# A change to a kernel

A Trainium2 kernel in raw Bass. Each change is traced through the code before it is run; then its result is given, and at the end why.

## The inputs

From the reference program:

~~~python
D_MODEL = 1024
BATCH = 1
SEQ = 1024
DEPTH = 1
DEC_BATCH = 1
DEC_SEQ = 1024
PAST_LEN = 128
N_HEADS_A = 8
HEAD_DIM_A = 64
DILATED_CONFIGS = ((128, 1), (512, 4), (2048, 16))
N_HEADS_B = 8
Q_LORA_RANK = 256
KV_LORA_RANK = 128
QK_NOPE_DIM = 64
QK_ROPE_DIM = 32
V_HEAD_DIM = 64
WIDTH_A = N_HEADS_A * HEAD_DIM_A
WIDTH_B = N_HEADS_B * V_HEAD_DIM
MIX_WIDTH = WIDTH_A + WIDTH_B
IN_PROJ_WIDTH = 3 * WIDTH_A + Q_LORA_RANK + KV_LORA_RANK + QK_ROPE_DIM
D_FF = 2816
CONV_WIDTH = 3
ROPE_THETA = 10000.0
EPS = 1e-6
Q_BLOCK = 128
NEG = -1e30
kernel_name = "hymba_dilated_mla_convffn_encoder"
_drawn_inputs = setup_inputs
def setup_inputs(seed: int = 0) -> dict:
    key = jax.random.key(seed)
    ks = jax.random.split(key, 20)
    f32 = jnp.float32
    def w(k, shape, fan_in):
        return jax.random.normal(k, shape, f32) * (fan_in ** -0.5)
    def gain(k, shape):
        return 1.0 + 0.1 * jax.random.normal(k, shape, f32)
    return {
        "x_prompt": jax.random.normal(ks[0], (BATCH, SEQ, D_MODEL), f32),
        "x_sample": jax.random.normal(ks[1], (DEC_BATCH, DEC_SEQ, D_MODEL), f32),
        "g_attn": gain(ks[2], (DEPTH, D_MODEL)),
        "w_in": w(ks[3], (DEPTH, D_MODEL, IN_PROJ_WIDTH), D_MODEL),
        "g_q_lora": gain(ks[4], (DEPTH, Q_LORA_RANK)),
        "w_uq": w(ks[5], (DEPTH, Q_LORA_RANK, N_HEADS_B * (QK_NOPE_DIM + QK_ROPE_DIM)), Q_LORA_RANK),
        "g_kv_lora": gain(ks[6], (DEPTH, KV_LORA_RANK)),
        "w_ukv": w(ks[7], (DEPTH, KV_LORA_RANK, N_HEADS_B * (QK_NOPE_DIM + V_HEAD_DIM)), KV_LORA_RANK),
        "g_out_a": gain(ks[8], (DEPTH, WIDTH_A)),
        "g_out_b": gain(ks[9], (DEPTH, WIDTH_B)),
        "w_o": w(ks[10], (DEPTH, MIX_WIDTH, D_MODEL), MIX_WIDTH),
        "g_ffn": gain(ks[11], (DEPTH, D_MODEL)),
        "w_up": w(ks[12], (DEPTH, D_MODEL, 2 * D_FF), D_MODEL),
        "w_conv": w(ks[13], (DEPTH, CONV_WIDTH, 2 * D_FF), CONV_WIDTH),
        "b_conv": 0.02 * jax.random.normal(ks[14], (DEPTH, 2 * D_FF), f32),
        "w_down": w(ks[15], (DEPTH, D_FF, D_MODEL), D_FF),
        "g_final": gain(ks[16], (D_MODEL,)),
    }
def setup_inputs(seed=0):
    import zlib
    import numpy as np
    out = dict(_drawn_inputs(seed))
    spreads = {}
    factors = {'b_conv': 5.052}
    for name, (base, spread) in spreads.items():
        noise = np.random.default_rng([zlib.crc32(name.encode()), seed]).standard_normal(out[name].shape)
        drawn = base * np.exp(spread * noise) if base else spread * noise
        out[name] = __import__('jax').numpy.asarray(drawn.astype(out[name].dtype))
    for name, factor in factors.items():
        out[name] = (out[name] * factor).astype(out[name].dtype)
    return out
~~~

## The kernel

This version passes the check below. Parts that the changes do not touch are left out, as marked.

~~~python
from contextlib import ExitStack
import concourse.bass as bass
from concourse import mybir
ALU = mybir.AluOpType
ACT = mybir.ActivationFunctionType
AXX = mybir.AxisListType.X
F32 = mybir.dt.float32
F32R = mybir.dt.float32r
BF16 = mybir.dt.bfloat16
P = 128
N_SEQ = 2
S = 1024
# ... lines 13 to 15 left out
HEADS = 8
HA = 64
ROT = 32
HB = HA + ROT
WA = HEADS * HA
RQ, RKV = 256, 128
RC = RQ + RKV
F = 2816
NCH = F // (2 * P)
COL = 256
# ... lines 26 to 28 left out
SCALE_A = float(HA) ** -0.5
# ... lines 30 to 42 left out
BLOCKS = V0 + NT
SLOTS = 6
SLOT_SEQ = BLOCKS // SLOTS * 16
ROPES = 2 + 2 * U_QK
C_LAST = 5
OPS_A, OPS_B = 8, 4
# ... lines 49 to 59 stand in the diff
            return nc.alloc_sbuf_tensor_at(name, shape, dt, offset=BASE + int(offset_kb * 1024))
        def scratch(name, shape):
            return nc.dram_tensor(name, shape, F32, kind="Internal").ap()
        def sem(name):
            return ctx.enter_context(nc.semaphore(name))
# ... lines 65 to 71 stand in the diff
        sd = place("sd", [P, 32], F32, 2.875)
        rs = place("rs", [P, 32], F32, 3.0)
        mx = place("mx", [P, 4], F32, 3.125)
# ... lines 75 to 80 stand in the diff
        wc_lo = place("wc_lo", [P, NK, COL + KV_COLS], F32R, R_Q + 13)
        W_AT = (R_Q, R_Q + 16, R_O, R_Q)
        w_hi = [place(f"w_hi{u}", [P, NK, COL], F32R, W_AT[u]) for u in range(U_QK)]
        w_lo = [place(f"w_lo{u}", [P, NK, COL], F32R, W_AT[u] + 8) for u in range(U_QK)]
        wv_hi = place("wv_hi", [P, NK, WA], F32R, R_Q + 16)
        wv_lo = place("wv_lo", [P, NK, WA], F32R, R_O)
# ... lines 87 to 97 left out
        at_hi = place("at_hi", [P, NK, S], F32R, R_X)
        at_lo = place("at_lo", [P, NK, S], F32R, R_X + 32)
# ... lines 100 to 104 left out
        NUQ, NUKV = HEADS * HB, HEADS * 2 * HA
# ... lines 106 to 116 left out
        d_qn = scratch("d_qn", (2, HEADS * HA, S))
        d_qr = scratch("d_qr", (2, 2, HEADS * 16, S))
        d_kn = scratch("d_kn", (2, HEADS * HA, S))
# ... lines 120 to 125 left out
        ot = place("ot", [P, 2 * P], F32, R_X + 30)
        prob = [place(f"prob{i}", [P, S], F32, R_X + 8 + 4 * i) for i in range(2)]
# ... lines 128 to 132 left out
        v2_b = [place(f"v2b{i}", [P, NT, P], F32R, R_X + 4 * i) for i in range(2)]
# ... lines 134 to 136 left out
        wo_hi = [place(f"wo_hi{i}", [P, NK, COL], F32R, R_X + 32 + 16 * i) for i in range(2)]
        wo_lo = [place(f"wo_lo{i}", [P, NK, COL], F32R, R_X + 40 + 16 * i) for i in range(2)]
        wost = place("wost", [P, NK, COL], F32, R_REST)
        gout = place("gout", [P, D], F32, R_REST + 8)
        xn = [place(f"xn{i}", [P, D], F32, R_X + 16 + 4 * i) for i in range(2)]
        gffn = place("gffn", [P, D], F32, R_X + 24)
        junk2 = place("junk2", [P, D], BF16, R_X + 28)
        wu_hi = [place(f"wu_hi{b}", [P, NK, P], F32R, R_X + 8 * b) for b in range(4)]
        wu_lo = [place(f"wu_lo{b}", [P, NK, P], F32R, R_X + 8 * b + 4) for b in range(4)]
        wd_hi = [place(f"wd_hi{f}", [P, D], F32R, R_X + 32 + 8 * f) for f in range(2)]
        wd_lo = [place(f"wd_lo{f}", [P, D], F32R, R_X + 36 + 8 * f) for f in range(2)]
        h_hi = [place(f"h_hi{f}", [P, S], F32R, R_X + 48 + 8 * f) for f in range(2)]
        h_lo = [place(f"h_lo{f}", [P, S], F32R, R_X + 52 + 8 * f) for f in range(2)]
# ... lines 150 to 154 left out
        pair = [ctx.enter_context(nc.psum_tensor(f"pair{i}", [P, 2 * 512], F32)) for i in range(4)]
        def bank(i):
            return pair[i // 2][:, 512 * (i % 2):512 * (i % 2) + 512]
        s_phase, s_passed = sem("phase_ended"), sem("wait_passed")
        s_idn, s_const, s_eps = sem("identity_landed"), sem("constants_landed"), sem("eps_set")
        s_x = [sem(f"x_tile_landed{i}") for i in range(2)]
        s_inw, s_gin, s_wst, s_whi, s_wlo = sem("input_tables_landed"), sem("input_gain_landed"), sem("w_unit_landed"), sem("w_hi_split"), sem("w_lo_split")
        s_ss, s_std, s_rs, s_xn = sem("squares_summed"), sem("rms_ready"), sem("rrms_ready"), sem("tile_normalised")
        s_tr, s_ahi, s_alo = sem("tile_transposed"), sem("act_hi_split"), sem("act_lo_split")
        s_mm, s_eva, s_evd = sem("unit_product_ready"), sem("unit_evicted_by_act"), sem("unit_evicted_by_dve")
        s_css, s_cstd, s_crs, s_cn = sem("c_squares"), sem("c_rms"), sem("c_rrms"), sem("c_normalised")
        s_ctr, s_chi, s_clo, s_rot = sem("c_transposed"), sem("c_hi_split"), sem("c_lo_split"), sem("rotary_products")
        s_tab = sem("rotary_tables_landed")
        s_bw, s_bwh, s_bwl = sem("b_weights_landed"), sem("b_weights_hi"), sem("b_weights_lo")
        s_blk, s_bhi, s_blo = sem("block_product_ready"), sem("block_hi_in_slot"), sem("block_lo_in_slot")
        s_rm, s_rr = sem("block_rotary_products"), sem("block_rotated")
        s_sl = [sem(f"slot_written_out{i}") for i in range(SLOTS)]
        s_logc = sem("log_count_landed")
        s_opa = [sem(f"a_operands_landed{i}") for i in range(2)]
        s_opb = [sem(f"b_operands_landed{i}") for i in range(2)]
        s_va = [sem(f"a_values_landed{i}") for i in range(2)]
        s_vb = [sem(f"b_values_landed{i}") for i in range(2)]
# ... lines 177 to 183 stand in the diff
        s_cw = [sem(f"conv_taps_landed{b}") for b in range(4)]
        s_uhi, s_ulo = sem("mlp_w_hi_split"), sem("mlp_w_lo_split")
        s_up, s_ci, s_c0, s_cv = sem("up_ready"), sem("conv_middle"), sem("conv_left"), sem("conv_done")
        s_sg, s_h, s_hhi, s_hlo = sem("gate_silu"), sem("hidden_ready"), sem("hidden_hi"), sem("hidden_lo")
        s_dn, s_ya = sem("down_ready"), sem("down_added")
        s_uph, s_cih, s_th = sem("last_up_half_ready"), sem("conv_half_middle"), sem("conv_half_step")
        s_hp, s_hhip, s_hlop = sem("hidden_part_ready"), sem("hidden_part_hi"), sem("hidden_part_lo")
        s_warm, s_whp = sem("table_loaded"), sem("w_hi_half_split")
        s_gf, s_out = sem("final_gain_landed"), sem("output_written")
        block = ctx.enter_context(nc.Block())
# ... lines 194 to 205 left out
        @block.sync
        def _(sp):
            def begin(s, ph):
                await_(sp, s_phase, s * (PHASES * ENGINES) + (ph * ENGINES + ONE))
            w_in_v = w_in.rearrange("(k p) n -> p k n", p=P)
            w_o_v = w_o.rearrange("(k p) n -> p k n", p=P)
            w_up_v = w_up.rearrange("(k p) n -> p k n", p=P)
            x_v = x_seqs.rearrange("(t p) n -> t p n", p=P)
            out_v = out.rearrange("(t p) n -> t p n", p=P)
            def load_first(row):
                sp.dma_start(xt[0][:], x_v[row]).then_inc(s_x[0], 16)
                sp.dma_start(gin[:], g_attn.partition_broadcast(P)).then_inc(s_gin, 16)
            def load_input_weights(row):
                sp.dma_start(wst[:], w_in_v[:, :, 3 * WA:3 * WA + RQ]).then_inc(s_wst, 16)
                sp.dma_start(xt[1][:], x_v[row + 1]).then_inc(s_x[1], 16)
# ... lines 221 to 227 stand in the diff
                await_(sp, s_out, s * (16 * NT) + ONE)
                sp.dma_start(glora[:, 0:RQ], g_q.partition_broadcast(P)).then_inc(s_inw, 16)
                sp.dma_start(glora[:, RQ:RC], g_kv.partition_broadcast(P)).then_inc(s_inw, 16)
                def load_unit(u):
                    await_(sp, s_wlo, s * U_ALL + u)
                    sp.dma_start(wst[:], w_in_v[:, :, (u - U_C) * COL:(u - U_C + 1) * COL]).then_inc(s_wst, 16)
# ... lines 234 to 244 left out
                for table, values in ((cos_tb, cos_bt), (sin_tb, sin_bt), (cos_ta, cos_at), (sin_ta, sin_at)):
                    sp.dma_start(table[:], values).then_inc(s_tab, 16)
                def blocks_written(n):
                    for i in range(n - SLOTS, n):
                        await_(sp, s_sl[i % SLOTS], s * SLOT_SEQ + 16 * (i // SLOTS + 1) + ONE)
                def load_a(h):
                    e, rows = h % 2, slice(h * 32, (h + 1) * 32)
                    for a in range(2):
                        for r in range(2):
                            to = slice(a * HA + r * 32, a * HA + (r + 1) * 32)
# ... lines 255 to 257 left out
                def load_b(h):
                    e, nope = h % 2, slice(h * HA, (h + 1) * HA)
                    sp.dma_start(qb[e][0:HA].bitcast(F32), d_qn[:, nope, :].rearrange("a p n -> p a n")).then_inc(s_opb[e], 16)
                    sp.dma_start(kb[e][0:HA].bitcast(F32), d_kn[:, nope, :].rearrange("a p n -> p a n")).then_inc(s_opb[e], 16)
                    for r in range(2):
                        to = slice(HA + r * 16, HA + (r + 1) * 16)
                        sp.dma_start(qb[e][to].bitcast(F32),
                                     d_qr[:, r, h * 16:(h + 1) * 16, :].rearrange("a p n -> p a n")).then_inc(s_opb[e], 16)
                def load_shared_keys(e):
                    sp.dma_start(kb[e][HA:HB].bitcast(F32), d_kr.rearrange("a p n -> p a n")).then_inc(s_opb[e], 16)
# ... lines 268 to 311 left out
                with sp.Fori(2, U_O) as j:
                    await_(sp, s_wlo, s * U_ALL + j + U_IN)
                    sp.dma_start(wost[:], w_o_v[:, :, bass.ds(j * COL, COL)]).then_inc(s_wst, 16)
                def slot_free(u):
                    await_(sp, s_ulo, s * (6 * NCH) + u - 2)
                def load_up(b, c, slot):
                    col = (b % 2) * F + (b // 2) * P
                    sp.dma_start(ust[slot][:].rearrange("p (k n) -> p k n", k=NK),
                                 w_up_v[:, :, bass.ds(c * (2 * P) + col, P)]).then_inc(s_ust[slot], 16)
                def load_taps(b, c):
                    sp.dma_start(cw[b][:], conv_wb[:, bass.ds(c * 16 + 4 * b, 4)]).then_inc(s_cw[b], 16)
                def load_down(f, c, slot):
                    sp.dma_start(ust[slot][:], w_down[bass.ds(c * (2 * P) + f * P, P), :]).then_inc(s_ust[slot], 16)
# ... lines 325 to 333 left out
                sp.dma_start(gfin[:], g_final.partition_broadcast(P)).then_inc(s_gf, 16)
                with sp.Fori(0, NCH - 1) as c:
# ... lines 336 to 350 left out
                for t in range(NT):
                    await_(sp, s_xn, s * (4 * NT) + 3 * NT + t + 1)
                    sp.dma_start(out_v[s * NT + t], x1[:, t, :]).then_inc(s_out, 16)
                end(sp)
            sp.wait_ge(s_out, N_SEQ * 16 * NT + ONE)
            for t in range(2):
# ... lines 357 to 362 stand in the diff
                n = len(passes)
                for i, (lhs, rhs) in enumerate(passes):
                    mm = pe.matmul(dst, lhs, rhs, start=(i == 0), stop=(i == n - 1))
                return mm
            def transpose_tile(src, dst):
                for k in range(NK):
                    tr = pe.transpose(dst[:, k * P:(k + 1) * P], src[:, k * P:(k + 1) * P], idn[:])
                tr.then_inc(s_tr, 1)
            def unit(t, whi, wlo, n, dst, at_hi, at_lo):
                tok = slice(t * P, (t + 1) * P)
# ... lines 373 to 378 left out
            with pe.Fori(0, N_SEQ) as s:
                def c_transposed(tc):
# ... lines 381 to 383 left out
                    for k in range(3):
                        tr = pe.transpose(bank(6)[:, k * P:(k + 1) * P], cr[tc % 2][:, k * P:(k + 1) * P], idn[:])
                    tr.then_inc(s_ctr, 1)
                pe.wait_ge(s_ya, s * (NCH * NT) + YA_CREDIT)
# ... lines 388 to 392 left out
                for t in range(NT):
# ... lines 394 to 398 left out
                    if t == 0:
                        for u, c in enumerate((slice(0, COL), slice(COL, COL + KV_COLS))):
                            pe.wait_ge(s_wlo, s * U_ALL + u + 1)
                            passes = []
                            for k in range(NK):
                                tok = slice(0, P)
                                passes += [(at_hi[:, k, tok], wc_hi[:, k, c]), (at_hi[:, k, tok], wc_lo[:, k, c]),
                                           (at_lo[:, k, tok], wc_hi[:, k, c])]
                            mm = product(bank(0)[:, c], passes)
                            if u == 0:
                                next_x(1)
                        mm.then_inc(s_mm, 1)
                    else:
                        unit(t, wc_hi, wc_lo, COL + KV_COLS, bank(t % 4), at_hi, at_lo)
# ... lines 413 to 416 left out
                def lora_block(i, hi, lo, chunks, ch, tok, stationary_weights=True):
# ... lines 418 to 424 left out
                    product(bank((i + 4) % SLOTS), passes).then_inc(s_blk, 1)
# ... lines 426 to 428 left out
                for hf in range(2):
                    i, tok = hf * B_HALF, slice(hf * HALF, (hf + 1) * HALF)
                    pe.wait_ge(s_clo, s * NT + (4 if hf == 0 else NT))
                    for r in range(2):
                        lora_block(i + r, *uq, slice(WA + r * P, WA + (r + 1) * P), tok)
                    if hf == 0:
                        pe.wait_ge(s_eva, s * NT + NT)
                    for j in range(4):
                        if hf == 0 and 2 + j == C_LAST:
                            c_transposed(NT - 1)
                        lora_block(i + 2 + j, *uq, slice(j * P, (j + 1) * P), tok)
                    for j in range(4):
                        lora_block(i + 6 + j, *ukv, slice(j * P, (j + 1) * P), tok)
                    in_slot(i + 10 - SLOTS + 1)
                    for t in range(4):
                        tr = pe.transpose(bank((i + 10 + 4) % SLOTS)[0:ROT, t * P:(t + 1) * P], krot[:, 4 * hf + t, :], idn[:])
                    tr.then_inc(s_blk, 1)
                    for t in range(4):
                        at = (4 * hf + t) * P
                        lora_block(i + 11 + t, *ukv, slice(WA, 2 * WA), slice(at, at + P), False)
                for u in range(U_QK):
                    pe.wait_ge(s_wlo, s * U_ALL + U_C + u + 1)
                    for hf in range(2):
                        g, tok = 2 * u + hf, slice(hf * HALF, (hf + 1) * HALF)
                        in_slot(B_BLOCKS - 4 if g == 0 else B_BLOCKS if g == 1 else B_BLOCKS + 2 * (g - 1))
                        for r in range(2):
                            ch = slice(r * P, (r + 1) * P)
# ... lines 456 to 460 left out
                pe.wait_ge(s_wlo, s * U_ALL + U_IN)
                for t in range(NT):
                    tok = slice(t * P, (t + 1) * P)
                    in_slot(V0 + t - 3 if t >= 4 else B_BLOCKS)
                    passes = []
                    for k in range(NK):
# ... lines 467 to 473 stand in the diff
                def passes_b(e, q, k):
                    return [(qb[e][0:HB, 0, q], kb[e][0:HB, 0, k]), (qb[e][0:HB, 0, q], kb[e][0:HB, 1, k]),
                            (qb[e][0:HB, 1, q], kb[e][0:HB, 0, k])]
                def operands_a(e, h):
                    pe.wait_ge(s_opa[e], (s * (HEADS // 2) + h + 1) * (16 * OPS_A))
                def operands_b(e, h):
# ... lines 480 to 482 left out
                def scores(mixer, e, t):
                    q = slice(t * P, (t + 1) * P)
                    for half in range(2):
                        k = slice(half * 512, half * 512 + 512)
                        mm = product(pair[t % 2][:, k], mixer[0](e, q, k))
                    mm.then_inc(s_sc, 1)
                def pv(mixer, e, n, h, g, half):
                    if half != 1:
                        pe.wait_ge(s_ptlo, n * 16 + 4 * g + 4 + LO_CREDIT)
                        if g == 0:
                            pe.wait_ge(mixer[3][e], (s * (HEADS // 2) + h + 1) * 16)
                        pe.wait_ge(s_ot, n * 4 + (g + ONE))
                    keys = range(NT) if half is None else range(half * NT // 2, (half + 1) * NT // 2)
                    v2 = mixer[1]
                    for k in keys:
                        pe.matmul(bank(6)[:, 0:2 * P], v2[e][:, k, :], pt_hi[g % 2][:, k, :],
                                  start=(k == 0), stop=False)
                        mm = pe.matmul(bank(6)[:, 0:2 * P], v2[e][:, k, :], pt_lo[g % 2][:, k, :],
                                       start=False, stop=(k == NT - 1))
                    if half != 0:
                        mm.then_inc(s_pv, 1)
                def osum(n, g):
# ... lines 505 to 513 stand in the diff
                        pe.wait_ge(s_ptlo, n * 16 + 2 * t + hb - 1 + LO_CREDIT)
                        for k in range(4):
                            c = (4 * hb + k) * P
                            tr = pe.transpose(bank(4 + hb)[:, k * P:(k + 1) * P], prob[t % 2][:, c:c + P], idn[:])
                        tr.then_inc(s_pt, 1)
                    if t + 3 < NT or nxt:
                        pe.wait_ge(s_pr, n * 8 + t + 2)
# ... lines 521 to 526 left out
                def body(mixer, nxt, e, n, h, h_next):
                    for off, t, a in BODY:
# ... lines 529 to 532 left out
                        if a is not None and (a < 3 or nxt):
                            osum(n, a)
# ... lines 535 to 552 left out
                with pe.Fori(0, HEADS // 2 - 1) as j:
# ... lines 554 to 557 left out
                with pe.Fori(0, HEADS // 2 - 1) as j:
# ... lines 559 to 562 left out
                osum(b0 + (HEADS - 1), 3)
                end(pe)
                def up_half(b, half):
                    tok = slice(half * H, half * H + H)
# ... lines 567 to 571 left out
                def up(b, c, first, last=False):
# ... lines 573 to 580 left out
                    mm = up_half(b, 0)
                    if b == 3 and last:
                        mm.then_inc(s_uph, 1)
# ... lines 584 to 589 left out
                def wo_input(t):
                    pe.wait_ge(s_xn, s * (4 * NT) + NT + t + 1)
                    if t == 1:
                        pe.wait_ge(s_mid, s * (8 * HEADS) + (8 * HEADS + ONE))
# ... lines 594 to 597 left out
                for u in range(U_O):
                    pe.wait_ge(s_wlo, s * U_ALL + U_IN + u + 1)
                    for t in range(NT):
# ... lines 601 to 604 left out
                        pe.wait_ge(s_evd, s * EV_SEQ + u * NT + t - 3 + EV_CREDIT)
                        unit(t, wo_hi[u % 2], wo_lo[u % 2], COL, bank(t % 4), at2_hi, at2_lo)
# ... lines 607 to 611 left out
                pe.wait_ge(s_evd, s * EV_SEQ + U_O * NT - 2 + EV_CREDIT)
# ... lines 613 to 618 left out
                def down(c, tail):
# ... lines 620 to 623 left out
                    for t in range(NT):
                        if t == (PART // P if tail else 0):
                            pe.wait_ge(s_hlo, (s * NCH + c) * 2 + (2 + ONE))
                        tok = slice(t * P, (t + 1) * P)
                        pe.wait_ge(s_ya, (s * NCH + c) * NT + t - 1 + YA_CREDIT)
                        for half in range(2):
                            col = slice(half * 512, half * 512 + 512)
                            passes = []
                            for f in range(2):
                                passes += [(h_hi[f][:, tok], wd_hi[f][:, col]), (h_hi[f][:, tok], wd_lo[f][:, col]),
                                           (h_lo[f][:, tok], wd_hi[f][:, col])]
                            mm = product(pair[2 + t % 2][:, col], passes)
                        mm.then_inc(s_dn, 1)
# ... lines 637 to 643 left out
                with pe.Fori(1, NCH - 1) as c:
# ... lines 645 to 648 left out
        @block.scalar
        def _(act):
            def squares(src, n_cols, junk_buf, col, done, j0=0):
                act.activation(junk_buf[:, j0:j0 + n_cols], src, ACT.Square, accum_out=ss[:, col:col + 1]).then_inc(done, 1)
            def rms(col, n, n_cols, done, inc=True):
                op = act.activation(sd[:, col:col + n], ss[:, col:col + n], ACT.Sqrt, bias=eps[:, 0:1], scale=1.0 / n_cols)
# ... lines 655 to 674 left out
            with act.Fori(0, N_SEQ) as s:
# ... lines 676 to 681 left out
                def c_hi(tc):
                    act.wait_ge(s_ctr, s * NT + tc + 1)
                    act.copy(ct_hi[:, :, tc * P:(tc + 1) * P],
                             bank(6)[:, 0:3 * P].rearrange("p (k n) -> p k n", k=3)).then_inc(s_chi, 1)
                act_hi(0, pair[2], tb, at_hi)
                w_split(1, wst[:, :, 0:KV_COLS], wc_hi[:, :, COL:COL + KV_COLS])
                act.wait_ge(s_out, s * (16 * NT) + ONE)
                for t in range(NT):
# ... lines 690 to 697 left out
                    act.copy(c[:], bank(t % 4)[:, 0:RC + ROT]).then_inc(s_eva, 1)
# ... lines 699 to 709 left out
                def write_out(i):
                    if i < B_BLOCKS:
                        hf, j = i // B_HALF, i % B_HALF
                        tok = slice(hf * HALF, (hf + 1) * HALF)
# ... lines 714 to 736 left out
                def slot_free(i):
                    if i > 1:
                        write_out(i - 2)
                    act.wait_ge(s_sl[i % SLOTS], s * SLOT_SEQ + (16 * (i // SLOTS) + ONE))
# ... lines 741 to 744 left out
                def values_hi(i, src):
                    slot_free(i)
                    act.wait_ge(s_blk, s * BLOCKS + i + 1)
                    act.copy(v_parts(i)[:, :, 0:HA], src.rearrange("p (h x) -> p h x", x=HA)).then_inc(s_bhi, 1)
# ... lines 749 to 753 left out
                for hf in range(2):
                    i = hf * B_HALF
                    rotary_hi(i, hf, -SCALE_B)
                    for j in range(8):
                        block_hi(i + 2 + j, bank((i + 2 + j + 4) % SLOTS), -SCALE_B if j < 4 else 1.0)
                        if hf == 0 and 2 + j == C_LAST - 1:
                            c_hi(NT - 1)
                    block_hi(i + 10, bank((i + 10 + 4) % SLOTS), 1.0, ROT)
                    for t in range(4):
                        values_hi(i + 11 + t, bank((i + 11 + t + 4) % SLOTS))
# ... lines 764 to 774 left out
                for t in range(NT):
                    values_hi(V0 + t, bank(t % 4))
# ... lines 777 to 784 left out
                def evict(n, g):
                    act.wait_ge(s_pv, n * 4 + g + 1)
                    act.copy(ot[:], bank(6)[:, 0:2 * P]).then_inc(s_ot, 1)
                def step(n, t):
                    for hb in range(2):
                        act.wait_ge(s_pt, n * 16 + 2 * t + hb + 1)
                        act.copy(pt_hi[t // 2 % 2][:, 4 * hb:4 * hb + 4, t % 2 * P:(t % 2 + 1) * P],
                                 bank(4 + hb).rearrange("p (k n) -> p k n", k=4)).then_inc(s_pthi, 1)
                def body(e, n, more, unit_o=None, near_end=None):
                    for off, t, a in BODY:
# ... lines 795 to 801 left out
                            evict(n, a)
                        if not off:
                            step(n, t)
                        elif more:
                            step(n + 1, t)
                        if t == 5 and unit_o is not None:
                            w_split(U_IN + unit_o, wost[:], wo_hi[unit_o][:])
# ... lines 809 to 820 stand in the diff
                for t in range(3):
                    prob_tile(0, a0, t + 1)
                    step(a0, t)
                with act.Fori(0, HEADS - 1) as j:
                    for e in range(2):
                        body(e, j * 2 + (a0 + e), True)
# ... lines 827 to 848 left out
                for t in range(NT):
                    act.wait_ge(s_evd, s * EV_SEQ + (U_O - 1) * NT + t + 1 + EV_CREDIT)
# ... lines 851 to 856 left out
                def conv(b, c):
# ... lines 858 to 861 left out
                    if b == 3:
                        act.wait_ge(s_hlo, (s * NCH + c) * 2 + (1 + ONE))
                    if b == 1:
                        act.wait_ge(s_hlo, (s * NCH + c) * 2 + ONE)
                    act.activation(dst[:], pair[b % 2][:], ACT.Identity, bias=cw[b][:, 3:4], scale=cw[b][:, 1:2]).then_inc(s_ci, 1)
                def conv_half(c, half):
                    K = (s * NCH + c) * 4 + 3
                    tok = slice(half * H, half * H + H)
                    if half == 0:
                        act.wait_ge(s_uph, s + 1)
                        act.wait_ge(s_cw[3], (s * NCH + c + 1) * 16)
                        act.wait_ge(s_hlo, (s * NCH + c) * 2 + (1 + ONE))
# ... lines 874 to 915 left out
                with act.Fori(1, NCH - 1) as c:
# ... lines 917 to 920 left out
                for t in range(NT):
                    act.wait_ge(s_ya, (s * NCH + NCH - 1) * NT + t + 1 + YA_CREDIT)
# ... lines 923 to 926 left out
        @block.vector
        def _(dve):
            def normalise(dst, src, gain, col, idx, halves=1):
                dve.wait_ge(s_std, idx + 1)
                dve.reciprocal(rs[:, col:col + halves], sd[:, col:col + halves]).then_inc(s_rs, 1)
                dve.wait_ge(s_rs, idx + 1)
                w = D // halves
                for i in range(halves):
                    c = slice(i * w, (i + 1) * w)
                    op = dve.scalar_tensor_tensor(dst[:, c], src[:, c], rs[:, col + i:col + i + 1], gain[:, c], ALU.mult, ALU.mult)
                op.then_inc(s_xn, 1)
            def act_lo(t, src, idx, at_hi, at_lo):
                dve.wait_ge(s_ahi, idx + 1)
                tok = slice(t * P, (t + 1) * P)
                dve.tensor_tensor(at_lo[:, :, tok], src[:].rearrange("p (k n) -> p k n", k=NK),
                                  at_hi[:, :, tok].bitcast(F32), ALU.subtract).then_inc(s_alo, 1)
            def rotate(dst, src, cos, sin, heads, width, ta, tb_, idx, done):
                h = width // 2
                bc = lambda a, n: a.unsqueeze(1).to_broadcast([P, heads, n])
                dve.tensor_tensor(ta, src, bc(cos, width), ALU.mult)
                dve.tensor_tensor(tb_[:, :, 0:h], src[:, :, h:width], bc(sin[:, 0:h], h), ALU.mult)
                dve.tensor_tensor(tb_[:, :, h:width], src[:, :, 0:h], bc(sin[:, h:width], h), ALU.mult).then_inc(s_rot, 1)
# ... lines 949 to 955 stand in the diff
            def unit_lo(i, src, hi, lo):
                dve.wait_ge(s_whi, i + 1)
                dve.tensor_tensor(lo, src, hi.bitcast(F32), ALU.subtract).then_inc(s_wlo, 1)
            def first_tile(s):
                dve.wait_ge(s_gin, (s + 1) * 16)
# ... lines 961 to 967 stand in the diff
                def w_split(u, src, hi, lo):
                    unit_lo(s * U_ALL + u, src, hi, lo)
                def xnorm(t):
                    normalise(xt[t % 2][:], xt[t % 2][:], gin[:], 2 * t, xb + t)
                def c_lo(tc):
                    dve.wait_ge(s_chi, s * NT + tc + 1)
                    tok = slice(tc * P, (tc + 1) * P)
                    dve.tensor_tensor(ct_lo[:, :, tok], bank(6)[:, 0:3 * P].rearrange("p (k n) -> p k n", k=3),
# ... lines 976 to 980 left out
                for t in range(NT):
# ... lines 982 to 990 left out
                    dve.scalar_tensor_tensor(c[:, 0:RQ], c[:, 0:RQ], rs[:, q0:q0 + 1], glora[:, 0:RQ], ALU.mult, ALU.mult)
                    dve.scalar_tensor_tensor(c[:, RQ:RC], c[:, RQ:RC], rs[:, q0 + 1:q0 + 2], glora[:, RQ:RC], ALU.mult, ALU.mult)
                    rotate(krot[:, t, :].unsqueeze(1), c[:, RC:RC + ROT].unsqueeze(1), cosb[:, t, :], sinb[:, t, :], 1, ROT,
                           pra[:].unsqueeze(1), prb[:].unsqueeze(1), s * NT + t, s_cn)
# ... lines 995 to 1002 left out
                def block_lo(i, src, scale, rows=P):
# ... lines 1004 to 1007 left out
                    else:
                        op = dve.scalar_tensor_tensor(lo, src[0:rows, :], scale, hi, ALU.mult, ALU.subtract)
                    op.then_inc(s_blo, 1)
                def values_lo(i, src):
                    dve.wait_ge(s_bhi, s * BLOCKS + i + 1)
                    dve.tensor_tensor(v_parts(i)[:, :, HA:P], src.rearrange("p (h x) -> p h x", x=HA),
                                      v_parts(i)[:, :, 0:HA].bitcast(F32), ALU.subtract).then_inc(s_blo, 1)
                def rotary_lo(i, k, t1, t2, cos, sin, scale):
# ... lines 1016 to 1018 left out
                    dve.tensor_tensor(rp[0][:], t1, cos, ALU.mult)
                    dve.tensor_tensor(rp[1][:], t2, sin, ALU.mult)
                    dve.tensor_tensor(rp[2][:], t2, cos, ALU.mult)
                    dve.tensor_tensor(rp[3][:], t1, sin, ALU.mult).then_inc(s_rm, 1)
                    dve.wait_ge(s_rm, s * ROPES + k + 1)
                    dve.tensor_tensor(rp[0][:], rp[0][:], rp[1][:], ALU.subtract).then_inc(s_rr, 1)
                    dve.tensor_tensor(rp[2][:], rp[2][:], rp[3][:], ALU.add).then_inc(s_rr, 1)
# ... lines 1026 to 1028 left out
                for hf in range(2):
                    i, tok = hf * B_HALF, slice(hf * HALF, (hf + 1) * HALF)
                    rotary_lo(i, hf, bank((i + 4) % SLOTS), bank((i + 5) % SLOTS), cos_tb[:, tok], sin_tb[:, tok], -SCALE_B)
                    for j in range(8):
                        block_lo(i + 2 + j, bank((i + 2 + j + 4) % SLOTS), -SCALE_B if j < 4 else 1.0)
                        if hf == 0 and 2 + j == C_LAST - 1:
                            c_lo(NT - 1)
                    block_lo(i + 10, bank((i + 10 + 4) % SLOTS), 1.0, ROT)
                    for t in range(4):
                        values_lo(i + 11 + t, bank((i + 11 + t + 4) % SLOTS))
                    if hf == 0:
                        w_split(2, wst[:], w_hi[0][:], w_lo[0][:])
                for g in range(2 * U_QK):
                    tok = slice(g % 2 * HALF, (g % 2 + 1) * HALF)
# ... lines 1043 to 1047 left out
                    if g in (5, 6):
                        if g == 5:
                            dve.wait_ge(s_blk, s * BLOCKS + B_BLOCKS + 12)
                        c = slice((g - 5) * COL, (g - 4) * COL)
                        w_split(g + 1, wst[:], wv_hi[:, :, c], wv_lo[:, :, c])
                for t in range(NT):
                    values_lo(V0 + t, bank(t % 4))
                end(dve)
                def row_min(mixer, n, t):
                    m = mx[:, t % 4:t % 4 + 1]
                    sc = pair[t % 2][:]
                    if mixer == 0:
                        await_(dve, s_sc, n * 8 + t + 1)
                        u0 = (NT - 1 - t) * P
                        dve.tensor_tensor_reduce(sc, sc, logc[:, u0:u0 + S], 1.0, 3e38, ALU.add, ALU.min, m).then_inc(s_max, 1)
# ... lines 1063 to 1077 stand in the diff
                        dst = (slice(None), slice(4 * hb, 4 * hb + 4), slice(t % 2 * P, (t % 2 + 1) * P))
                        dve.tensor_tensor(pt_lo[t // 2 % 2][dst], bank(4 + hb).rearrange("p (k n) -> p k n", k=4),
                                          pt_hi[t // 2 % 2][dst].bitcast(F32), ALU.subtract).then_inc(s_ptlo, 1)
# ... lines 1081 to 1087 stand in the diff
                            step(n + 1, t)
                        if not off and t + 3 < NT:
                            row_min(mixer, n, t + 3)
                        elif nxt is not None:
                            row_min(nxt, n + 1, (t + 3) % NT)
# ... lines 1093 to 1104 stand in the diff
                    onorm(0)
                a0, b0 = s * (2 * HEADS), s * (2 * HEADS) + HEADS
                dve.wait_ge(s_logc, (s + 1) * 16)
                for t in range(3):
                    row_min(0, a0, t)
                for t in range(3):
                    step(a0, t)
                    row_min(0, a0, t + 3)
                with dve.Fori(0, HEADS // 2 - 1) as j:
                    for e in range(2):
                        body(0, 0, e, j * 2 + (a0 + e), j * (2 * HA) + e * HA)
                body(0, 0, 0, a0 + (HEADS - 2), (HEADS - 2) * HA)
                body(0, 1, 1, a0 + (HEADS - 1), (HEADS - 1) * HA)
                with dve.Fori(0, HEADS // 2 - 1) as j:
                    for e in range(2):
                        body(1, 1, e, j * 2 + (b0 + e), j * (2 * HA) + (WA + e * HA))
                body(1, 1, 0, b0 + (HEADS - 2), WA + (HEADS - 2) * HA, 0)
                body(1, None, 1, b0 + (HEADS - 1), WA + (HEADS - 1) * HA, 1, first_onorm)
                onorm(1)
                end(dve)
                def add_unit(u, t):
                    if u == 0:
                        dve.wait_ge(s_x1[t], (s + 1) * 16)
                    dve.wait_ge(s_mm, s * (MM_SEQ) + (1 + u) * NT + t + 1)
                    col = slice(u * COL, (u + 1) * COL)
                    dve.tensor_tensor(x1[:, t, col], bank(t % 4)[:, 0:COL], x1[:, t, col], ALU.add).then_inc(s_evd, 1)
                def split(u, slot, hi, lo):
# ... lines 1132 to 1165 left out
                def conv(b, c):
# ... lines 1167 to 1169 left out
                    dve.scalar_tensor_tensor(buf[:, 1:S], u[:, 0:S - 1], cw[b][:, 0:1], buf[:, 1:S], ALU.mult, ALU.add).then_inc(s_c0, 1)
                    dve.wait_ge(s_c0, K + 1)
                    dve.scalar_tensor_tensor(buf[:, 0:S - 1], u[:, 1:S], cw[b][:, 2:3], buf[:, 0:S - 1], ALU.mult, ALU.add).then_inc(s_cv, 1)
                def hidden(f, c):
# ... lines 1174 to 1176 left out
                    dve.tensor_tensor(cv[:], cg[:], cv[:], ALU.mult).then_inc(s_h, 1)
                    dve.wait_ge(s_hhi, i + 1)
                    dve.tensor_tensor(h_lo[f][:], cv[:], h_hi[f][:].bitcast(F32), ALU.subtract).then_inc(s_hlo, 1)
                def hidden_halves(c):
# ... lines 1181 to 1184 left out
                    dve.scalar_tensor_tensor(cv[:, 1:H], u[:, 0:H - 1], left, cv[:, 1:H], ALU.mult, ALU.add).then_inc(s_th, 1)
                    dve.wait_ge(s_th, 2 * s + 1)
                    dve.scalar_tensor_tensor(cv[:, 0:H - 1], u[:, 1:H], right, cv[:, 0:H - 1], ALU.mult, ALU.add).then_inc(s_th, 1)
                    dve.wait_ge(s_sg, i + 1)
                    dve.wait_ge(s_th, 2 * s + 2)
                    dve.tensor_tensor(cv[:, 0:PART], cg[:, 0:PART], cv[:, 0:PART], ALU.mult).then_inc(s_hp, 1)
# ... lines 1191 to 1193 left out
                    dve.scalar_tensor_tensor(cv[:, H:S], u[:, H - 1:S - 1], left, cv[:, H:S], ALU.mult, ALU.add).then_inc(s_c0, 1)
                    dve.wait_ge(s_c0, K + 1)
                    dve.scalar_tensor_tensor(cv[:, H - 1:S - 1], u[:, H:S], right, cv[:, H - 1:S - 1], ALU.mult, ALU.add).then_inc(s_cv, 1)
                    dve.wait_ge(s_cv, K + 1)
                    dve.tensor_tensor(cv[:, PART:S], cg[:, PART:S], cv[:, PART:S], ALU.mult).then_inc(s_h, 1)
                    dve.wait_ge(s_hhi, i + 1)
                    dve.tensor_tensor(h_lo[1][:, PART:S], cv[:, PART:S], h_hi[1][:, PART:S].bitcast(F32), ALU.subtract).then_inc(s_hlo, 1)
                def add_down(t, c):
                    dve.wait_ge(s_dn, (s * NCH + c) * NT + t + 1)
                    dve.tensor_tensor(x1[:, t, :], pair[2 + t % 2][:], x1[:, t, :], ALU.add).then_inc(s_ya, 1)
# ... lines 1204 to 1230 left out
                with dve.Fori(1, NCH - 1) as c:
# ... lines 1232 to 1242 left out
def tables():
    import numpy as np
    def rotary(width):
        half = width // 2
        inv = (np.float32(10000.0) ** (-np.arange(half, dtype=np.float32) * np.float32(2.0 / width))).astype(np.float32)
        ang = np.arange(S, dtype=np.float32)[:, None] * inv[None, :]
        cos, sin = np.cos(ang).astype(np.float32), np.sin(ang).astype(np.float32)
        per_tile = lambda a: np.ascontiguousarray(a.reshape(NT, P, width).transpose(1, 0, 2))
        return per_tile(np.concatenate([cos, cos], 1)), per_tile(np.concatenate([-sin, sin], 1))
    def rotary_t(width, heads):
        half = width // 2
        inv = (np.float32(10000.0) ** (-np.arange(half, dtype=np.float32) * np.float32(2.0 / width))).astype(np.float32)
        ang = np.tile(np.arange(S, dtype=np.float32)[None, :] * inv[:, None], (heads, 1))
        return np.cos(ang).astype(np.float32), np.sin(ang).astype(np.float32)
    ca, sa = rotary_t(HA, 4)
    cbt, sbt = rotary_t(ROT, HEADS)
    cb, sb = rotary(ROT)
    d = np.arange(MASK_W)[None, :] - (S - P) - np.arange(P)[:, None]
    count = sum(((np.abs(d) <= window // 2) & (d % dil == 0)).astype(np.int64)
# ... lines 1262 to 1268 stand in the diff
    import numpy as np
    import concourse.bacc as bacc
    from concourse.bass_utils import run_bass_kernel_spmd
    a = lambda v: np.ascontiguousarray(v)
    conv = np.concatenate([np.asarray(w_conv)[0], np.asarray(b_conv)], 0).reshape(4, 2, NCH, 2, P)
    conv = conv.transpose(4, 2, 3, 1, 0).reshape(P, NCH * 16)
    w_in0, w_uq0, w_ukv0 = np.asarray(w_in)[0], np.asarray(w_uq)[0], np.asarray(w_ukv)[0]
    qk = w_in0[:, 0:2 * WA].reshape(D, 2, 2, 4, 2, HA // 2).transpose(0, 2, 1, 4, 3, 5).reshape(D, 2 * WA)
    w_in0 = np.concatenate([qk, w_in0[:, 2 * WA:]], 1)
    uq = w_uq0.reshape(RQ, HEADS, HB)
    uq_rot = uq[:, :, HA:].reshape(RQ, HEADS, 2, ROT // 2).transpose(0, 2, 1, 3)
    w_uq0 = np.concatenate([uq[:, :, 0:HA].reshape(RQ, WA), uq_rot.reshape(RQ, HEADS * ROT)], 1)
    w_ukv0 = w_ukv0.reshape(RKV, HEADS, 2, HA).transpose(0, 2, 1, 3).reshape(RKV, 2 * WA)
    arrays = dict(
        x_seqs=np.concatenate([np.asarray(x_prompt).reshape(S, D), np.asarray(x_sample).reshape(S, D)], 0),
        g_attn=np.asarray(g_attn)[0], w_in=w_in0, g_q=np.asarray(g_q_lora)[0],
        w_uq=w_uq0, g_kv=np.asarray(g_kv_lora)[0], w_ukv=w_ukv0,
        g_out=np.concatenate([np.asarray(g_out_a)[0], np.asarray(g_out_b)[0]], 0),
        w_o=np.asarray(w_o)[0], g_ffn=np.asarray(g_ffn)[0], w_up=np.asarray(w_up)[0], conv_wb=conv,
        w_down=np.asarray(w_down)[0], g_final=np.asarray(g_final), **tables())
    nc = bacc.Bacc("TRN2", target_bir_lowering=False, num_devices=1)
    args = {}
    for name, v in arrays.items():
        arrays[name] = v = a(v)
        args[name] = nc.dram_tensor(f"in_{name}", v.shape, mybir.dt.from_np(v.dtype), kind="ExternalInput").ap()
    args["out"] = nc.dram_tensor("out_y", (N_SEQ * S, D), F32, kind="ExternalOutput").ap()
# ... lines 1295 to 1297 left out
    return y[0:S].reshape(np.asarray(x_prompt).shape), y[S:].reshape(np.asarray(x_sample).shape)
~~~

## The check

Each version is built for the chip and then run in the instruction-level simulator with its race detector on. The run must end, and the outputs must be finite and agree with the reference within bounds. A version can fail by a data race, a semaphore race, a deadlock, NaN or inf, wrong values, a read of memory that it has not written, or a refusal by the build. The simulator fills memory that was never written with NaN and refuses most reads of bytes that still belong to an earlier tile.

## Change 1, to the kernel above

~~~diff
--- before.py
+++ after.py
@@ -49,11 +49,12 @@
 PHASES = 4
 ENGINES = 4
 LO_CREDIT = 2
+OF_CREDIT = 2
 EV_CREDIT = 4
 YA_CREDIT = 2
 ONE = 1
 def encoder_kernel(nc: bass.Bass, x_seqs, g_attn, w_in, g_q, w_uq, g_kv, w_ukv, g_out, w_o, g_ffn,
-                   w_up, conv_wb, w_down, g_final, ident, stack_ident, cos_at, sin_at, cos_bt, sin_bt,
+                   w_up, conv_wb, w_down, g_final, ident, cos_at, sin_at, cos_bt, sin_bt,
                    cos_b, sin_b, minus_log_count, out):
     with ExitStack() as ctx:
         def place(name, shape, dt, offset_kb):
@@ -65,7 +66,6 @@
         BASE = 16512
         R_O, R_C, R_Q, R_X, R_REST = 3.5, 35.5, 67.5, 131.5, 195.5
         idn = place("idn", [P, P], F32, 0)
-        stk = place("stk", [P, HA], F32, 0.5)
         cosb = place("cosb", [P, NT, ROT], F32, 0.75)
         sinb = place("sinb", [P, NT, ROT], F32, 1.75)
         ss = place("ss", [P, 32], F32, 2.75)
@@ -75,6 +75,7 @@
         den = place("den", [P, 2, NT], F32, 3.1875)
         rden = place("rden", [P, 4], F32, 3.25)
         eps = place("eps", [P, 1], F32, 3.28125)
+        of = [place(f"of{i}", [P, 2, HA], F32, R_X + 31 + 0.5 * i) for i in range(2)]
         warm = place("warm", [P, 1], F32, 3.4375)
         cw = [place(f"cw{b}", [P, 4], F32, 3.3125 + b / 32) for b in range(4)]
         wc_hi = place("wc_hi", [P, NK, COL + KV_COLS], F32R, R_Q)
@@ -177,7 +178,8 @@
         s_sc, s_max, s_pr = sem("scores_ready"), sem("row_min"), sem("probs_ready")
         s_pt, s_pthi, s_ptlo = sem("probs_transposed"), sem("pt_hi_split"), sem("pt_lo_split")
         s_pv, s_ot, s_rden = sem("pv_ready"), sem("ot_evicted"), sem("rden_ready")
-        s_mi, s_mid = sem("osum_ready"), sem("osum_bank_free")
+        s_mi, s_mid = sem("o_transposed"), sem("o_parts_added")
+        s_on = sem("o_normalised")
         s_x1 = [sem(f"residual_landed{i}") for i in range(NT)]
         s_og, s_gf2 = sem("output_gain_landed"), sem("mlp_gain_landed")
         s_ust = [sem(f"mlp_slot_landed{i}") for i in range(3)]
@@ -221,7 +223,6 @@
             load_first(0)
             sp.dma_start(idn[:], ident).then_inc(s_idn, 16)
             load_input_weights(0)
-            sp.dma_start(stk[:], stack_ident).then_inc(s_const, 16)
             sp.dma_start(cosb[:], cos_b).then_inc(s_const, 16)
             sp.dma_start(sinb[:], sin_b).then_inc(s_const, 16)
             with sp.Fori(0, N_SEQ) as s:
@@ -357,6 +358,17 @@
                 sp.wait_ge(s_x[t], 16 * (N_SEQ * NT // 2 + 1))
             sp.wait_ge(s_gin, 16 * (N_SEQ + 1))
             sp.wait_ge(s_inw, 16 * (N_SEQ * 2))
+        @block.gpsimd
+        def _(pool):
+            with pool.Fori(0, N_SEQ) as s:
+                with pool.Fori(0, 2 * HEADS) as h:
+                    for g in range(4):
+                        at = s * (8 * HEADS) + (h * 4 + g + 1)
+                        r2 = slice(g % 2 * 2, g % 2 * 2 + 2)
+                        pool.wait_ge(s_mid, at + ONE)
+                        pool.wait_ge(s_rden, at)
+                        pool.tensor_tensor(o[:, 2 * g:2 * g + 2, bass.ds(h * HA, HA)], of[g % 2][:],
+                                           rden[:, r2].unsqueeze(2).to_broadcast([P, 2, HA]), ALU.mult).then_inc(s_on, 1)
         @block.tensor
         def _(pe):
             def product(dst, passes):
@@ -467,7 +479,7 @@
                         passes += [(at_hi[:, k, tok], wv_hi[:, k, :]), (at_hi[:, k, tok], wv_lo[:, k, :]),
                                    (at_lo[:, k, tok], wv_hi[:, k, :])]
                     product(bank(t % 4), passes).then_inc(s_blk, 1)
-                pe.wait_ge(s_const, 16 * 3)
+                pe.wait_ge(s_const, 16 * 2)
                 end(pe)
                 def passes_a(e, q, k):
                     return [(q2[e][:, q], k2[e][:, 0, k]), (q2[e][:, q], k2[e][:, 1, k])]
@@ -505,9 +517,8 @@
                     pe.wait_ge(s_ot, n * 4 + (g + 1 + ONE))
                     pe.wait_ge(s_mid, n * 4 + (g + ONE))
                     for i in range(2):
-                        mm = pe.matmul(bank(7)[:, i * HA:(i + 1) * HA], ot[:, i * P:(i + 1) * P], stk[:],
-                                       start=True, stop=True)
-                    mm.then_inc(s_mi, 1)
+                        tr = pe.transpose(bank(7)[:, i * P:(i + 1) * P], ot[:, i * P:(i + 1) * P], idn[:])
+                    tr.then_inc(s_mi, 1)
                 def step(mixer, nxt, e, n, h_next, t):
                     pe.wait_ge(s_pr, n * 8 + t + 1)
                     for hb in range(2):
@@ -809,12 +820,12 @@
                         if off and t == 0 and near_end:
                             near_end()
                 def o_stats(t):
+                    act.wait_ge(s_on, (s * (2 * HEADS) + (2 * HEADS - 1)) * 4 + (t // 2 + 1 + OF_CREDIT))
                     act.activation(junk2[:, 0:WA], o[:, t, 0:WA], ACT.Square, accum_out=ss[:, 2 * t:2 * t + 1])
                     act.activation(junk2[:, WA:D], o[:, t, WA:D], ACT.Square, accum_out=ss[:, 2 * t + 1:2 * t + 2]).then_inc(s_ss, 1)
                     act.wait_ge(s_ss, xb + NT + t + 1)
                     rms(2 * t, 2, WA, s_std)
                 def first_o_stats():
-                    act.wait_ge(s_mid, (s * (2 * HEADS) + (2 * HEADS - 1)) * 4 + (1 + ONE))
                     o_stats(0)
                 a0 = s * (2 * HEADS)
                 prob_tile(0, a0, 0)
@@ -949,7 +960,7 @@
                 dve.wait_ge(s_rot, idx + 1)
                 dve.tensor_tensor(dst, ta, tb_, ALU.add).then_inc(done, 1)
             dve.memset(eps[:], EPS).then_inc(s_eps, 1)
-            for s_free, n in ((s_ptlo, LO_CREDIT), (s_evd, EV_CREDIT), (s_ya, YA_CREDIT), (s_mid, ONE), (s_ot, ONE),
+            for s_free, n in ((s_ptlo, LO_CREDIT), (s_evd, EV_CREDIT), (s_ya, YA_CREDIT), (s_mid, ONE), (s_ot, ONE), (s_on, OF_CREDIT),
                               (s_hlo, ONE), (s_phase, ONE), (s_out, ONE), *((s_sl[i], ONE) for i in range(SLOTS))):
                 for _ in range(n):
                     dve.sem_inc(s_free, 1)
@@ -961,7 +972,7 @@
                 normalise(xt[0][:], xt[0][:], gin[:], 0, s * (4 * NT))
             first_tile(0)
             unit_lo(0, wst[:], wc_hi[:, :, 0:COL], wc_lo[:, :, 0:COL])
-            dve.wait_ge(s_const, 16 * 3)
+            dve.wait_ge(s_const, 16 * 2)
             with dve.Fori(0, N_SEQ) as s:
                 xb = s * (4 * NT)
                 tb = s * (3 * NT)
@@ -1063,15 +1074,13 @@
                     else:
                         dve.wait_ge(s_sc, n * 8 + t + 1)
                         dve.tensor_reduce(m, sc, AXX, ALU.min).then_inc(s_max, 1)
-                def sums(e, g):
+                def sums(n, e, g):
+                    dve.wait_ge(s_on, n * 4 + (g - 2 + OF_CREDIT))
                     dve.reciprocal(rden[:, g % 2 * 2:g % 2 * 2 + 2], den[:, e, 2 * g:2 * g + 2]).then_inc(s_rden, 1)
-                def osum(n, g, col):
-                    r2 = slice(g % 2 * 2, g % 2 * 2 + 2)
+                def osum(n, g):
+                    parts = bank(7)[:, 0:2 * P].rearrange("p (i a x) -> p i a x", i=2, a=2)
                     dve.wait_ge(s_mi, n * 4 + g + 1)
-                    dve.wait_ge(s_rden, n * 4 + g + 1)
-                    dve.tensor_tensor(o[:, 2 * g:2 * g + 2, bass.ds(col, HA)],
-                                      bank(7)[:, 0:2 * HA].rearrange("p (i x) -> p i x", i=2),
-                                      rden[:, r2].unsqueeze(2).to_broadcast([P, 2, HA]), ALU.mult).then_inc(s_mid, 1)
+                    dve.tensor_tensor(of[g % 2][:], parts[:, :, 0, :], parts[:, :, 1, :], ALU.add).then_inc(s_mid, 1)
                 def step(n, t):
                     for hb in range(2):
                         dve.wait_ge(s_pthi, n * 16 + 2 * t + hb + 1)
@@ -1081,7 +1090,7 @@
                 def body(mixer, nxt, e, n, col, unit_o=None, near_end=None):
                     for off, t, a in BODY:
                         if a is not None:
-                            sums(e, a)
+                            sums(n, e, a)
                         if not off:
                             step(n, t)
                         elif nxt is not None:
@@ -1093,12 +1102,13 @@
                         if t == 5 and unit_o is not None:
                             w_split(U_IN + unit_o, wost[:], wo_hi[unit_o][:], wo_lo[unit_o][:])
                         if a is not None:
-                            osum(n, a, col)
+                            osum(n, a)
                         if off and t == 0 and near_end:
                             near_end()
                 def onorm(t):
                     if t >= 2:
                         dve.wait_ge(s_tr, tb + NT + t - 1)
+                    dve.wait_ge(s_on, (s * (2 * HEADS) + (2 * HEADS - 1)) * 4 + (t // 2 + 1 + OF_CREDIT))
                     normalise(xn[t % 2], o[:, t, :], gout, 2 * t, xb + NT + t, halves=2)
                 def first_onorm():
                     dve.wait_ge(s_og, (s + 1) * 16)
@@ -1262,7 +1272,7 @@
                 for window, dil in ((128, 1), (512, 4), (2048, 16)))
     logc = np.where(count > 0, -np.log(np.maximum(count, 1)), -NEG_HUGE).astype(np.float32)
     eye = np.eye(P, dtype=np.float32)
-    return dict(ident=eye, stack_ident=np.concatenate([np.eye(HA, dtype=np.float32)] * 2, 0),
+    return dict(ident=eye,
                 cos_at=ca, sin_at=sa, cos_bt=cbt, sin_bt=sbt, cos_b=cb, sin_b=sb, minus_log_count=logc)
 def kernel(x_prompt, x_sample, g_attn, w_in, g_q_lora, w_uq, g_kv_lora, w_ukv, g_out_a, g_out_b, w_o,
            g_ffn, w_up, w_conv, b_conv, w_down, g_final):
~~~

### Trace

1. The diff, hunk by hunk.
 - Constants and signature: `OF_CREDIT = 2`; the `stack_ident` argument goes.
 - Placements: `stk` goes; `of[0..1]`, `[P, 2, HA]` F32, at `R_X + 31` and `R_X + 31.5`.
 - Semaphores: `s_mi`, `s_mid` renamed; `s_on` added.
 - Sync: the `stk` load goes, so `s_const` totals 32.
 - New `block.gpsimd`: waits `s_mid`, `s_rden`; reads `of`, `rden`; writes `o`; increments `s_on`.
 - Tensor: the const wait becomes 32; `osum` makes two transposes of `ot` into bank 7, columns 0:256.
 - Scalar: `o_stats(t)` waits `s_on`; `first_o_stats` loses its `s_mid` wait.
 - Vector: two credits on `s_on`; const wait 32; `sums` gains a wait on `s_on`; `osum` adds two bank 7 parts into `of`; `onorm` waits `s_on`.
 - Tables: `stack_ident` leaves the dict.

2. Are the names and counts of the removed table closed? `stk` was read only by the removed matmul. The two loads left on `s_const` are `cosb` and `sinb`, 16 each, so 32, which both `wait_ge(s_const, 16 * 2)` lines use. The new `osum` reads `idn`, which earlier transposes also read. The dict and the signature lose the same name. Closed.

3. Does `of` overlap live bytes? One `of` is 2·64·4 = 512 B, so the pair covers R_X+31 to R_X+32. `ot` is 256·4 = 1 KiB at R_X+30, ending at 31. `wo_hi[0]` starts at R_X+32. `prob` covers 8 to 16, `v2_b` 0 to 8, `junk2` 28 to 30. `at_hi` covers 0 to 32 but belongs to the phase before `end(dve)`. `wu_lo[3]` covers 28 to 32 later. Its write comes after the output projection, which needs every normalised tile, and `onorm(6)` waits for the fourth Pool result of head 15. The attention buffers at lines 128 to 136 are partly left out, so an overlap there cannot be excluded; the printed ones are clear.

4. Are the transposes right in shape? `v2` is `[P, NT, P]`, 64 high and 64 low value columns, so `ot` has 128 rows: high sums, then low sums. Transposing `ot[:, i*P:(i+1)*P]` puts queries on partitions and 64 high plus 64 low columns at `bank(7)[:, i*P:(i+1)*P]`. The view `(i a x)`, i=2, a=2, x=64, splits them rightly. 256 fp32 columns are 1 KiB, inside one bank.

5. Is bank 7 ordered? For item k = n·4+g the PE waits `s_mid` ≥ k+1. With one credit that is k additions done, so item k-1 has been read. The DVE waits `s_mi` ≥ k+1. The tensor engine uses bank 7 also for `bank(4 + hb)`? That gives banks 4 and 5 only. Ordered.

6. Are the operands of the new add legal? `dve.tensor_tensor(of[g % 2][:], parts[:, :, 0, :], parts[:, :, 1, :], ALU.add)` takes both tensor inputs from PSUM. The Trainium skill's PSUM page says a VectorE instruction may take at most one tensor input from PSUM; given two, the second is read as zeros with no error reported. On silicon the low-value part would be lost. The printed DVE instructions elsewhere pair PSUM with SBUF. Whether the check models this is not shown, and the lost term is only the residue of the float32r split of the values, so the size of the error is small. This is a real fault on the chip and an uncertain one in the simulator.

7. Is the Pool instruction legal? It reads `of` and `rden` and writes `o`, all SBUF and F32, shape `[128, 2, 64]` on each side. No PSUM operand. Each core handles its own partitions, and no Pool instruction reads what another Pool instruction wrote.

8. Are Pool's reads after the writes? For item k, `at` = k+1. `s_mid` ≥ k+2 means k+1 additions done, so `of` for item k is written. `s_rden` ≥ k+1 means the reciprocal for item k is done. At s=1, h=0, g=0: `at` = 65, matching n = 16. Closed.

9. Are the reads of `o` ordered? `s_on` = 2 + finished Pool items once the credits are in. For t = 0 of sequence 0 both readers wait 60 + 1 + 2 = 63, so 61 items are done, which includes item 60 (head 15, g = 0). For t = 7 the wait is 66, 64 items. Correct, and it fixes the meaning of the credit: "item j finished" is `s_on` ≥ j + 3.

10. Is the reuse of the two slots ordered? `rden[:, g % 2 * 2 : ...]` and `of[g % 2]` have two slots each. Item k writes what Pool item k-2 reads, so the DVE needs "item k-2 finished", by step 9 `s_on` ≥ (k-2)+3 = k+1. The code has `dve.wait_ge(s_on, n * 4 + (g - 2 + OF_CREDIT))`, which is k.
 - k = 0: wait 0. k = 1: wait 1. Nothing to protect.
 - k = 2: wait 2, met by the two `sem_inc` credits alone, with no Pool item finished. The DVE then writes `rden[:, 0:2]`, which Pool item 0 reads.
 - k = 3: wait 3, item 0 finished; `rden[:, 2:4]` is read by item 1, not covered.
 - k = 33 (n = 8, g = 1): wait 33, 31 items finished, 0 to 30; item 31 reads slot 1 and is not covered.
 - k = 127: wait 127, 125 items finished, 0 to 124; item 125 reads slot 1, not covered.
 The wait is one short on each item from k = 2. The passing two-slot wait compares: `s_ya` ... `t - 1 + YA_CREDIT` with credit 2 asks for t-1 done, which includes t-2. Here the term is `g - 2`.

11. Does anything else order Pool item k-2 before the DVE's write of item k? Between `osum(k-2)` and `sums(k)` the DVE's waits include `s_pthi` (ACT), `s_sc` and `s_mi` (PE), and `sums(k-1)` waits `s_on` ≥ k-1, which is lower still. In the printed attention lines neither ACT nor PE waits on `s_on`; ACT does so only in `o_stats`, at the last head. Pool increments nothing but `s_on`. The `s_mid` and `s_rden` waits order DVE before Pool, not Pool before DVE. Lines 535 to 552 and 795 to 801 are partly left out, but `s_on` is new and every use of it is in the diff. So the path does not exist within a sequence.

12. Does the same gap touch `of`? `osum(n, g)` has only the `s_mi` wait of its own, so the write of `of[0]` at k = 2 is likewise unordered against Pool item 0's read. Time makes the clash unlikely, since a small Pool instruction has most of two items to finish, but nothing orders the accesses.

13. Can the semaphore itself be ambiguous? The credits come from DVE and the rest from Pool. The DVE's waits follow its own credits; ACT's waits of 63 and up in sequence 0 need both. Item counts rise in Pool's order. No deadlock: Pool waits only on earlier DVE work, and the DVE's waits are weaker than needed.

14. Ranking. The missing order on `rden` and `of` (steps 10 to 12) holds on every schedule and first appears in head 0 at g = 2, where a race detector compares Pool's read with the DVE's write. The double PSUM input of step 6 comes second: it gives a small value error if modelled, or a refusal if some builder check covers it. The forecast is a data race on `rden` between `sums` and the Pool multiply.

Verdict before the run: it fails with a data race (chance of passing: 10 in 100).

### Result

The version was refused by the build.

~~~text
AssertionError: tensor_tensor: in0 and in1 cannot both be in PSUM; an instruction reads at most one non-scalar input from PSUM (copy one to SBUF first)
  line 938, in encoder_kernel: @block.vector
  line 1125, in _: body(0, 0, e, j * 2 + (a0 + e), j * (2 * HA) + e * HA)
  line 1105, in body: osum(n, a)
  line 1083, in osum: dve.tensor_tensor(of[g % 2][:], parts[:, :, 0, :], parts[:, :, 1, :], ALU.add).then_inc(s_mid, 1)
~~~

## Trying a fix

Step 6 found it: the refused `tensor_tensor` at line 1083 takes both `parts` views of bank 7, in0 and in1, from PSUM. A copy into `of`, ordered before the add, supplies the SBUF input. Step 10's short `s_on` wait, hidden behind the refusal, also needs one more item.

~~~diff
--- before.py
+++ after.py
@@ -180,5 +180,5 @@
         s_pv, s_ot, s_rden = sem("pv_ready"), sem("ot_evicted"), sem("rden_ready")
         s_mi, s_mid = sem("o_transposed"), sem("o_parts_added")
-        s_on = sem("o_normalised")
+        s_on, s_oc = sem("o_normalised"), sem("o_high_part_copied")
         s_x1 = [sem(f"residual_landed{i}") for i in range(NT)]
         s_og, s_gf2 = sem("output_gain_landed"), sem("mlp_gain_landed")
@@ -1076,10 +1076,12 @@
                         dve.tensor_reduce(m, sc, AXX, ALU.min).then_inc(s_max, 1)
                 def sums(n, e, g):
-                    dve.wait_ge(s_on, n * 4 + (g - 2 + OF_CREDIT))
+                    dve.wait_ge(s_on, n * 4 + (g - 1 + OF_CREDIT))
                     dve.reciprocal(rden[:, g % 2 * 2:g % 2 * 2 + 2], den[:, e, 2 * g:2 * g + 2]).then_inc(s_rden, 1)
                 def osum(n, g):
                     parts = bank(7)[:, 0:2 * P].rearrange("p (i a x) -> p i a x", i=2, a=2)
                     dve.wait_ge(s_mi, n * 4 + g + 1)
-                    dve.tensor_tensor(of[g % 2][:], parts[:, :, 0, :], parts[:, :, 1, :], ALU.add).then_inc(s_mid, 1)
+                    dve.tensor_copy(of[g % 2][:], parts[:, :, 0, :]).then_inc(s_oc, 1)
+                    dve.wait_ge(s_oc, n * 4 + g + 1)
+                    dve.tensor_tensor(of[g % 2][:], parts[:, :, 1, :], of[g % 2][:], ALU.add).then_inc(s_mid, 1)
                 def step(n, t):
                     for hb in range(2):
~~~

The add now has one PSUM input, and `s_oc` orders it after the copy. The `sums` wait becomes k+1, so Pool item k-2 has finished before either slot is rewritten; that item needs only earlier Vector work, so no cycle arises. One semaphore is added and no SBUF space. The remaining risk is an overlap of `of` with a left-out placement, or a left-out ordering around Pool; both look less likely than a pass. Chance of passing: 84 in 100.

The patched version passed the check.

The run confirms that the patched version builds and agrees with the reference in the simulator; it was not run on a chip. The patch cures the refusal, since the addition now has one PSUM input; the wait on `s_oc` orders it after the copy. It costs one more Vector instruction and one more wait per addition, and one semaphore in all. The longer `s_on` wait was not tested alone, so no run shows the race that it closes.

## Why change 1 failed

The deciding rule is that a VectorE instruction may take at most one non-scalar input from PSUM. The message states it, and the Trainium skill's PSUM page gives the same limit. Before the change, the matmul with `stk` summed the high and low halves. DVE then multiplied one PSUM tensor by `rden`, which is in SBUF.

On a chip. The build refuses this version, so no program exists and nothing reaches a chip.

The trace in hindsight. Step 6 found the right line and the right limit. It then weighed only the chip and the simulator, in "This is a real fault on the chip and an uncertain one in the simulator", and left out the build. The check description names "a refusal by the build" as one way to fail, and both `parts` operands are plainly in PSUM.

Step 14 did name "a refusal if some builder check covers it", but put it second. It ranked a race that needs a run above an illegal operand, although the build comes before any run, so the verdict named the wrong failure.

The count in step 10 holds on recounting. With two credits, "Pool item k-2 finished" means `s_on` ≥ k+1, and `n * 4 + (g - 2 + OF_CREDIT)` gives k. That race was never run. The patched version's `g - 1 + OF_CREDIT` gives k+1, and because `sums` precedes `osum` for each item, that one wait covers both `rden` and `of`.

To carry over. For each VectorE instruction that reads PSUM, check which memory each tensor input is in: at most one may be in PSUM, and pointer scalars do not count. For `tensor_tensor` the build refuses two, before any race or value error can show.
